# A change to a kernel

A Trainium2 kernel in raw Bass. Each change is traced through the code before it is run; then its result is given, and at the end why.

## The inputs

From the reference program:

~~~python
D_MODEL = 1024
BATCH = 1
SEQ = 256
DEPTH = 4
N_MIXERS = 3
HEAD_DIM = 64
N_HEADS = 12
MIX_WIDTH = N_HEADS * HEAD_DIM
N_MEM = 256
N_MEM_HEADS = 4
MEM_WIDTH = N_MEM_HEADS * HEAD_DIM
ROPE_DIM = HEAD_DIM // 4
ROPE_THETA = 500000.0
POS_OFFSET_RANGE = 8192
IDX_HEADS = 8
IDX_DIM = 64
TOPK_MAX = 256
QBLOCK_A = 64
DIL_PAIRS = ((128, 1), (512, 4), (2048, 16))
B_GROUP_HEADS = 4
B_V_DIM = MIX_WIDTH // B_GROUP_HEADS
MOBA_BLOCK = 256
MOBA_TOPK = 3
QBLOCK_C = 16
D_FF = -(-8 * D_MODEL // (3 * 256)) * 256
ALPHA = (2 * DEPTH) ** 0.25
BETA = (8 * DEPTH) ** -0.25
LN_EPS = 1e-5
WIDTH_A = 3 * MIX_WIDTH + IDX_HEADS * IDX_DIM + IDX_HEADS + IDX_DIM + MEM_WIDTH
WIDTH_BC = 3 * MIX_WIDTH + MEM_WIDTH
DEPTH_2 = 2
RW_HEADS = 8
RW_HEAD = 64
RW_DIM = RW_HEADS * RW_HEAD
RW_LORA_W = 64
RW_LORA_A = 64
RW_LORA_G = 128
RW_SPLITS = [RW_DIM, 2 * RW_DIM, 3 * RW_DIM, 3 * RW_DIM + RW_LORA_W,
             3 * RW_DIM + RW_LORA_W + RW_LORA_A]
SG_GROUPS = 4
SG_CHUNK = 128
def setup_inputs(seed=0):
    out = dict(first_inputs(seed))
    for name, value in second_inputs(seed + 1).items():
        if name != "x":
            out[name + "_2"] = value
    return out
def setup_inputs(seed=0):
    import zlib
    import numpy as np
    out = dict(_drawn_inputs(seed))
    spreads = {}
    factors = {'mem_ln_g': 8.0,
     'mem_ln_b': 5.239,
     'idx_kn_g': 6.04,
     'idx_kn_b': 8.0,
     'rw_w2_2': 8.0,
     'rw_a0_2': 2.786,
     'rw_k_k_2': 6.945,
     'rw_k_a_2': 4.851,
     'rw_gn_g_2': 8.0,
     'rw_gn_b_2': 8.0,
     'sg_ln_g_2': 8.0,
     'sg_ln_b_2': 8.0,
     'mla_q_norm_2': 8.0,
     'mla_kv_norm_2': 8.0,
     'moe_b_group_2': 8.0,
     'moe_b_expert_2': 8.0}
    for name, (base, spread) in spreads.items():
        noise = np.random.default_rng([zlib.crc32(name.encode()), seed]).standard_normal(out[name].shape)
        drawn = base * np.exp(spread * noise) if base else spread * noise
        out[name] = jnp.asarray(drawn.astype(out[name].dtype))
    for name, factor in factors.items():
        out[name] = (out[name] * factor).astype(out[name].dtype)
    return out
~~~

## The kernel

This version passes the check below. Parts that the changes do not touch are left out, as marked.

~~~python
import math
from contextlib import ExitStack, contextmanager
import numpy as np
import concourse.bass as bass
from concourse import mybir
ALU = mybir.AluOpType
ACT = mybir.ActivationFunctionType
AX = mybir.AxisListType
F32 = mybir.dt.float32
I32 = mybir.dt.int32
U32 = mybir.dt.uint32
P = 128
D = 1024
SEQ = 256
NT = SEQ // P
KD = D // P
MASKED = -1.0e30
# ... lines 18 to 45 left out
GROUPS, PER_GROUP = 4, 8
EXPERTS = GROUPS * PER_GROUP
MOE_FF = 512
TOGETHER = 4
ROUNDS = EXPERTS // TOGETHER
PIECES = 6 * TOGETHER
PLACES = P // TOGETHER
COLUMNS = EXPERTS
# ... lines 54 to 62 stand in the diff
FFN_HELD = 3
FIRST_LAYERS = DEPTH
SECOND_LAYERS = DEPTH_2
ROOTS = NT * (1 + 2 * FIRST_LAYERS + len(range(0, FIRST_LAYERS, 3)) + 3 * SECOND_LAYERS
              + 3 * len(range(0, SECOND_LAYERS, 2)) + len(range(1, SECOND_LAYERS, 2)))
# ... lines 68 to 85 left out
def router_const(name):
    lo = ROUTER_CONST + CONST_AT[name][0] - CONST_AT["numbers"][0]
    return slice(lo, lo + CONST_AT[name][1])
# ... lines 89 to 91 left out
        at, n = CONST_AT[name]
# ... lines 93 to 113 left out
    put("numbers", np.tile(np.arange(EXPERTS), (P, 1)))
    put("places", np.tile(np.arange(PLACES), (P, 1)))
# ... lines 116 to 124 left out
    def skip(self, k=1):
        self.n += k
    def next(self, k=1):
        self.n += k
        return self.value()
    def due(self):
        self.n += 1
        return self.turn is not None or self.n > 0
    def value(self):
        if self.turn is None:
            return self.n
        i, per = self.turn
        assert self.n > 0
        return i * per + self.n
@contextmanager
def rounds(eng, count, per):
    first = {t: t.n for t in per}
# ... lines 142 to 151 left out
def build(nc, A, out):
    ctx = ExitStack()
    with ctx:
        def sem(name):
            return ctx.enter_context(nc.semaphore(name))
        def psum(name, banks):
            return ctx.enter_context(nc.psum_tensor(name, [P, banks, 512], F32))
        ring = ctx.enter_context(nc.sbuf_tensor("ring", [P, RING, SLOT], F32))
# ... lines 160 to 163 left out
        ints = ctx.enter_context(nc.sbuf_tensor("ints", [P, 16 + SECOND_LAYERS], U32))
# ... lines 165 to 167 left out
        arena = ctx.enter_context(nc.sbuf_tensor("arena", [P, ARENA], F32))
        def at(offset, *dims):
            n = math.prod(dims)
            assert offset + n <= ARENA, (offset, dims)
            v = arena[:, offset:offset + n]
            if len(dims) == 1:
                return v
            names = "abcde"[:len(dims)]
            return v.rearrange(f"p ({' '.join(names)}) -> p {' '.join(names)}",
                               **dict(zip(names, dims)))
        xT = at(0, KD, SEQ)
        mixT = at(2048, KD, SEQ)
        memT = at(4096, KD, SEQ)
        PROJ = 6144
# ... lines 182 to 188 left out
        ATT = QKT + 21 * SEQ + NT * 512
        S1 = at(ATT, 2, NT, 1, SEQ)
        Pn = at(ATT + 3072, 2, NT, SEQ)
        PT = at(ATT + 4096, 2, NT, SEQ)
# ... lines 193 to 205 left out
        GATE = PROJ
        gates = at(GATE, NT, COLUMNS)
        logits36 = at(GATE + 80, NT, GROUPS + EXPERTS)
        picked = at(GATE + 160, NT, GROUPS, PER_GROUP)
        group_hot = at(GATE + 224, NT, GROUPS)
        group8 = at(GATE + 240, NT, 8)
        top8 = at(GATE + 256, NT, 8)
        router = at(GATE + 272, NT, 16)
        hot = at(GATE + 304, NT, EXPERTS)
        numbers = at(GATE + 368, EXPERTS)
        chosen = at(GATE + 400, NT, COLUMNS)
        place_of = at(GATE + 480, NT, COLUMNS)
        late_gates = at(GATE + 560, NT, EXPERTS)
        most = at(GATE + 624, 8)
        places = at(GATE + 640, PLACES)
        PAIR = GATE + 768
# ... lines 222 to 227 left out
        gathering = at(PAIR + 3840, NT, P)
        gated = at(PAIR + 4096, NT, P)
        moe_sum = at(2048, NT, D)
# ... lines 231 to 238 stand in the diff
        rw_G = at(RW + 2048, RW_HEADS, 4 * P)
# ... lines 240 to 269 left out
        latentT = at(2304, 4, SEQ)
# ... lines 271 to 276 stand in the diff
        bn = small[:, 32:56].rearrange("p (t f) -> p t f", t=NT)
# ... lines 278 to 289 left out
        lin = psum("lin", 4)
        trp = psum("trp", 2)
        sco = psum("sco", 2)
        slot_full = [sem(f"slot_full{s}") for s in range(RING + EXPERT_EXTRA)]
        slots_used = sem("slots_used")
        x_loaded, second_tile_loaded, input_loaded = sem("x_loaded"), sem("second_tile_loaded"), sem("input_loaded")
        proj_done = sem("proj_done")
# ... lines 297 to 312 left out
        selected, selection_used = sem("selected"), sem("selection_used")
        x_ordered = sem("x_ordered")
        pair_out, combined, y_added = sem("pair_out"), sem("combined"), sem("y_added")
        overflow_known = sem("overflow_known")
        rest_loaded = [sem(f"rest_loaded{n}") for n in range(SECOND_LAYERS)]
        rest_gate_up = [sem(f"rest_gate_up{n}") for n in range(SECOND_LAYERS)]
        rest_silu = [sem(f"rest_silu{n}") for n in range(SECOND_LAYERS)]
        rest_hidden = [sem(f"rest_hidden{n}") for n in range(SECOND_LAYERS)]
        rest_output = [sem(f"rest_output{n}") for n in range(SECOND_LAYERS)]
        rest_added = [sem(f"rest_added{n}") for n in range(SECOND_LAYERS)]
        gm_full, gm_done = sem("gm_full"), sem("gm_done")
        vec_for_pe, vec_for_act = sem("vec_for_pe"), sem("vec_for_act")
        act_for_pe, act_for_vec = sem("act_for_pe"), sem("act_for_vec")
        pe_for_act, pe_for_vec = sem("pe_for_act"), sem("pe_for_vec")
# ... lines 327 to 332 left out
        dve_step = sem("dve_step")
        root_asked, root_done = sem("root_asked"), sem("root_done")
        pool_step = sem("pool_step")
# ... lines 336 to 341 stand in the diff
            return [(t, k) for t in range(NT) for k in range(NT) if k <= t or not causal_pair]
        def logit_columns(t, causal_pair):
            lo = t * (P if causal_pair else SEQ)
            return slice(lo, lo + (P * (t + 1) if causal_pair else SEQ))
# ... lines 346 to 349 left out
        def cross_bank(h, b):
            return sco[:, b, 0:SEQ] if h == XA_HEADS - 1 else lin[:, 2 * ((h + 1) % 2) + b, 0:SEQ]
# ... lines 352 to 359 left out
        def _(sp):
            free = Tally(slots_used, ahead=RING)
            place = [0]
            def slot():
                if free.due():
                    sp.wait_ge(slots_used, free.value())
                s = place[0] % RING
                place[0] += 1
                return s
            def load(s, lo, hi, src):
                dst = ring[:, s, lo:hi]
                if len(src.shape) == 3:
                    dst = dst.rearrange("p (k n) -> p k n", k=src.shape[1])
                sp.dma_start(dst, src).then_inc(slot_full[s], 16)
            def load_chunk(w, c, n, per=4):
                K = w.shape[0]
                per = min(per, K // P)
                for k in range(0, K // P, per):
                    load(slot(), 0, per * n,
                         w[k * P:(k + per) * P, c:c + n].rearrange("(k p) n -> p k n", p=P))
# ... lines 380 to 382 left out
            def load_units_out(w):
                def halves(s, u, c):
                    for e in range(2):
                        src = w[384 * u + 192 * e:384 * u + 192 * e + 192, c:c + 512].rearrange("(j r) n -> r j n", r=64)
                        place_at = UNIT_ORDER.index(3 * u) % 4
                        dst = ring[64 * e:64 * e + 64, s, 512 * place_at:512 * (place_at + 3)].rearrange("p (j n) -> p j n", j=3)
# ... lines 389 to 413 left out
            def load_moe(layer):
                s = slot()
                v = ring[:, s, 0:KD * 36].rearrange("p (k n) -> p k n", k=KD)
                for lo, hi, name in ((0, GROUPS, "moe_w_group_2"), (GROUPS, 36, "moe_w_expert_2")):
                    sp.dma_start(v[:, :, lo:hi], A[name][layer].rearrange("(k p) n -> p k n", p=P)).then_inc(slot_full[s], 16)
                load(s, 512, 516, rows(A["moe_b_group_2"][layer]))
# ... lines 420 to 432 stand in the diff
                    for m, src in enumerate((src for part in same_parts for src in part), i * PIECES):
                        s = slots[m]
                        if m >= RING + EXPERT_EXTRA:
                            sp.wait_ge(slots_used, before + m - RING - EXPERT_EXTRA + 1)
                        elif s < RING:
                            sp.wait_ge(slots_used, before + (s - before) % RING - RING + 1)
# ... lines 439 to 444 left out
                with sp.If(overflow):
                    sp.wait_ge(slots_used, place[0])
                    with rounds(sp, EXPERTS, {t_added: 1}) as i:
                        sp.wait_ge(rest_added[layer], t_added.next())
                        for n, src in enumerate(pieces(i, "(k p) n -> p k n")):
                            dst = ring[:, n, :].rearrange("p (k n) -> p k n", k=src.shape[1])
                            sp.dma_start(dst, src).then_inc(rest_loaded[layer], 16)
# ... lines 452 to 489 left out
            for layer in range(SECOND_LAYERS):
# ... lines 491 to 522 left out
                else:
# ... lines 524 to 530 left out
                    for w in (A["mla_wq_b_2"][j], A["mla_wkv_b_2"][j]):
                        for k in range(2):
                            load(slot(), 0, w.shape[1], w[k * P:(k + 1) * P, :])
                    load_linear(A["mla_w_out_2"][j])
                load_ln(A["ln1_g_2"][layer], A["ln1_b_2"][layer])
                if layer == 0:
                    load(slot(), 0, SLOT, A["mem_2"][0].rearrange("(t p) d -> p t d", p=P))
# ... lines 538 to 545 stand in the diff
                load_moe(layer)
                if layer + 1 < SECOND_LAYERS:
                    load_chunk(A["xa_wkv_2"][layer + 1], 0, 512)
# ... lines 549 to 554 left out
        def _(pe):
            full = [Tally(s) for s in slot_full]
            place = [0]
            t_proj = Tally(proj_done, ahead=2)
# ... lines 559 to 571 left out
            t_vec, t_act = Tally(vec_for_pe), Tally(act_for_pe)
            tr_items = [0]
            lin_items = [0]
            pairs_done = [0]
            def slot(loads=1):
                s = place[0] % RING
                place[0] += 1
                pe.wait_ge(slot_full[s], full[s].next(16 * loads))
                return s
# ... lines 581 to 583 left out
            def mm(o, lhsT, rhs, start=True, stop=True):
                return nc.tensor.matmul(o, lhsT, rhs, start=start, stop=stop)
# ... lines 586 to 612 left out
            def even_lin():
                lin_items[0] += lin_items[0] % 2
# ... lines 615 to 643 left out
            def linear_chunk(srcT, K, n, after_each=None):
                kt = K // P
                per = min(4, kt)
                pair = 2 * (lin_items[0] % 2)
                lin_items[0] += 1
                if t_proj.due():
                    pe.wait_ge(proj_done, t_proj.value())
                for k0 in range(0, kt, per):
                    s = slot()
                    w = ring[:, s, 0:per * n].rearrange("p (k n) -> p k n", k=per)
                    for t in range(NT):
                        for k in range(per):
                            last = mm(lin[:, pair + t, 0:n], srcT[:, k0 + k, t * P:(t + 1) * P], w[:, k, :],
                                      start=k0 + k == 0, stop=k0 + k == kt - 1)
                        if t == NT - 1:
                            last.then_inc(slots_used, 1)
                        if after_each is not None:
                            after_each()
# ... lines 662 to 664 left out
            def next_memory_kv(between):
                even_lin()
                pair = 2 * (lin_items[0] % 2)
# ... lines 668 to 679 left out
            def transposes(pieces, free_slots=0):
# ... lines 681 to 684 left out
                for j, src in enumerate(pieces):
# ... lines 686 to 688 left out
                    elif free_slots:
                        ins.then_inc(slots_used, 1)
# ... lines 691 to 703 left out
            def cross_scores(h):
                if t_exp.due():
                    pe.wait_ge(exp_done, t_exp.value())
# ... lines 707 to 711 left out
            def cross_turn(h):
                pe.wait_ge(p_done, t_p.next())
                for t in range(NT):
                    for k in range(NT):
# ... lines 716 to 729 stand in the diff
                pairs_done[0] += count
                def logits(i):
                    j = base + i
                    parts, _, causal_pair = pairs[i]
# ... lines 734 to 756 left out
                def values(i):
                    j = base + i
                    _, v, causal_pair = pairs[i]
                    pe.wait_ge(pair_PT_done, 2 * j + 2)
                    if j >= 2:
                        pe.wait_ge(pair_stored, j - 1)
                    if i == 0 and banks_free is not None:
                        banks_free()
                    bank = lin[:, 2 + j % 2, :]
                    for at_column, weights in ((0, v), (SEQ, None)):
                        for k in range(NT):
                            c = turned_columns(k, causal_pair)
                            lo = at_column + SEQ - (c.stop - c.start)
                            for e in range(2):
                                last = mm(bank[64 * e:64 * e + 64, lo:at_column + SEQ], weights[e][k] if weights else ones[:, :],
                                          pair_PT[j % 2][:, e, c], start=k == 0, stop=k == NT - 1)
                    last.then_inc(pair_summed, 1)
# ... lines 774 to 1058 left out
            def mla():
# ... lines 1060 to 1065 left out
                def columns_of_heads(w, width, first, free_slots=0):
                    for c in range(2):
                        pair = pair_of_banks()
# ... lines 1069 to 1087 left out
                pair = pair_of_banks()
# ... lines 1089 to 1096 left out
                for c in range(2):
                    pair = pair_of_banks()
# ... lines 1099 to 1103 left out
                pe.wait_ge(vec_for_pe, t_vec.next())
# ... lines 1105 to 1114 left out
                first = attend_pairs(pairs)
                output_linear(mixT, stored={b: (pair_stored, first + 1 + b) for b in range(KD)})
            def memory_attention(layer):
                if layer == 0:
                    even_lin()
                    linear_columns(memT, 2, lambda: x_columns(1, 2))
                    linear(memT, D, D)
# ... lines 1122 to 1128 stand in the diff
                    for h in range(2):
                        cross_scores(h)
                linear_columns(xT, 2, None, first_scores)
                first = t_pv.n + 4
                for h in range(0, XA_HEADS, 2):
                    for n in range(2):
                        cross_turn(h + n)
                    if h == 0:
                        pe.wait_ge(proj_done, t_proj.n + 2)
# ... lines 1138 to 1160 stand in the diff
                mm(sco[:, 1, 64:64 + COLUMNS], every, chosen[:, 0, :], stop=False)
                mm(sco[:, 1, 64:64 + COLUMNS], earlier, chosen[:, 1, :], start=False)
                mm(sco[:, 1, 128:128 + COLUMNS], every, chosen[:, 0, :], stop=False)
                mm(sco[:, 1, 128:128 + COLUMNS], every, chosen[:, 1, :], start=False).then_inc(slots_used, 1)
                banks = [tr_items[0] % 2, 1 - tr_items[0] % 2]
# ... lines 1166 to 1172 stand in the diff
                    parts = []
                    for _ in range(TOGETHER):
# ... lines 1175 to 1178 left out
                def gather():
                    pe.wait_ge(selected, t_selected.next())
                    for half in range(2):
                        for k in range(4):
                            for t in range(NT):
                                last = mm(trp[:, banks[half], k * P:(k + 1) * P], moe_x[:, t, half, k, :], gathering[:, t, :],
                                          start=t == 0, stop=t == NT - 1)
                        last.then_inc(tr_full, 1)
                def combine(t):
# ... lines 1188 to 1193 stand in the diff
                for i in range(ROUNDS):
                    pe.wait_ge(tr_done, t_columns.next(2))
                    for gate_or_up in range(2):
                        for half in range(2):
                            parts = expert_parts(4)
                            for k in range(4):
                                for r, wk in zip(expert_rows, parts):
                                    last = mm(sco[r, gate_or_up, :], rowsT[:, 4 * half + k, r], wk[:, k, :],
                                              start=half + k == 0, stop=half == 1 and k == 3)
                                    if k == 3:
                                        last.then_inc(slots_used, 1)
# ... lines 1205 to 1216 left out
                    pe.wait_ge(selected, t_selected.next())
                    for t in range(NT):
                        last = nc.tensor.transpose(trp[:, banks[1], t * P:(t + 1) * P], gated[:, t, :], ident[:, :])
                    last.then_inc(tr_full, 1)
# ... lines 1221 to 1226 stand in the diff
                        for f in range(2):
                            for n in range(2):
                                for r, wd in zip(expert_rows, parts):
                                    last = mm(lin[r, n, :], pair_hT[:, 2 * half + f, r], wd[:, f, n * 512:(n + 1) * 512],
                                              start=half + f == 0, stop=half + f == 2)
                                    if f + n == 2:
                                        last.then_inc(slots_used, 1)
# ... lines 1234 to 1244 left out
                pe.wait_ge(y_added, t_y.n)
# ... lines 1246 to 1404 left out
        def _(act):
# ... lines 1406 to 1415 left out
            def even_lin():
                lin_items[0] += lin_items[0] % 2
            def evacuate_linear(K, N, dst):
                evacuate_chunks(K, chunks_of(N), dst)
# ... lines 1420 to 1435 left out
            def tile_columns(dstT, t):
                for b in range(0, KD, 4):
                    evacuate_transposes(dstT[:, b:b + 4, t * P:(t + 1) * P])
            def columns(dstT):
                for t in range(NT):
                    tile_columns(dstT, t)
# ... lines 1442 to 1595 left out
            def evacuate_columns(dst, chunks, scale=1.0):
                for c in chunks:
                    act.wait_ge(slots_used, used.next(2))
                    pair = 2 * (lin_items[0] % 2)
# ... lines 1600 to 1603 left out
            def mla():
                def evacuate_full(dst, scale=1.0):
                    act.wait_ge(lin_full, t_lin.next())
                    pair = 2 * (lin_items[0] % 2)
# ... lines 1608 to 1612 left out
                    nc.scalar.activation(dst, src, ACT.Copy, scale=scale).then_inc(proj_done, 1)
# ... lines 1614 to 1628 left out
            def memory_attention(layer):
# ... lines 1630 to 1636 stand in the diff
                    cross_exponents(h)
                evacuate_columns(xa_qT, (1,), scale)
                for h in range(0, XA_HEADS, 2):
# ... lines 1640 to 1643 left out
                            cross_exponents(2 + n)
# ... lines 1645 to 1656 stand in the diff
                last.then_inc(act_for_vec, 1)
                banks = [tr_items[0] % 2, 1 - tr_items[0] % 2]
                def gathered():
                    for half in range(2):
                        act.wait_ge(tr_full, t_tr.next())
# ... lines 1662 to 1667 stand in the diff
                    used.skip(2 * TOGETHER)
                    act.wait_ge(tr_full, t_tr.next())
                    nc.scalar.activation(pair_hT.rearrange("p a b -> p (a b)"), trp[:, banks[0], :], ACT.Copy).then_inc(tr_done, 1)
                    act.wait_ge(tr_full, t_tr.next())
                    nc.scalar.activation(spreadT.rearrange("p a b -> p (a b)"), trp[:, banks[1], 0:NT * P], ACT.Copy).then_inc(tr_done, 1)
                    if i + 1 < ROUNDS:
                        gathered()
                    act.wait_ge(slots_used, used.next(2 * TOGETHER))
                    nc.scalar.activation(pair_y, lin[:, 0:2, :].rearrange("p a b -> p (a b)"), ACT.Copy).then_inc(pair_out, 1)
# ... lines 1677 to 1682 stand in the diff
                    with rounds(act, EXPERTS, {t_gate_up: 4}):
                        for f in range(4):
                            act.wait_ge(rest_gate_up[layer], t_gate_up.next())
                            nc.scalar.activation(rest_silu_g, sco[:, 0, 0:SEQ], ACT.Silu).then_inc(rest_silu[layer], 1)
            columns(xT)
            for layer in range(FIRST_LAYERS):
# ... lines 1689 to 1693 left out
                if layer == 0:
                    used.skip(1)
                    columns(memT)
                    act.wait_ge(vec_for_act, t_vec.next())
                    nc.scalar.activation(small[:, 0:32], small[:, 96:128], ACT.Sin).then_inc(act_for_vec, 1)
# ... lines 1699 to 1749 left out
            for layer in range(SECOND_LAYERS):
# ... lines 1751 to 1755 left out
                tile_columns(xT, 0)
                if layer == 0:
                    used.skip(1)
                    columns(memT)
# ... lines 1760 to 1766 stand in the diff
                    evacuate_columns(xa_kT, (0,))
                    used.skip(1)
                    columns(xT)
# ... lines 1770 to 1772 left out
        def _(pool):
# ... lines 1774 to 1782 left out
        def _(dve):
            used = Tally(slots_used)
            t_step = Tally(dve_step)
            t_proj = Tally(proj_done)
            t_act, t_pe = Tally(act_for_vec), Tally(pe_for_vec)
# ... lines 1788 to 1800 left out
            place = [0]
            def passed(n, loads=1):
                for _ in range(n):
                    ring_fill[place[0] % RING] += 16 * loads
                    place[0] += 1
                used.skip(n)
# ... lines 1807 to 2002 left out
            def spread(v, n):
                return v.unsqueeze(2).to_broadcast([P, v.shape[1], n])
# ... lines 2005 to 2022 left out
                def settle(ins):
                    ins.then_inc(dve_step, 1)
                    dve.wait_ge(dve_step, t_step.next())
# ... lines 2026 to 2227 left out
            def mla():
# ... lines 2229 to 2238 left out
                V.tensor_reduce(squares, mla_tmp, AX.X, ALU.add).then_inc(dve_step, 1)
# ... lines 2240 to 2248 left out
                dve.wait_ge(proj_done, t_proj.next())
# ... lines 2250 to 2255 left out
                dve.wait_ge(proj_done, t_proj.next())
# ... lines 2257 to 2260 left out
                        ins.then_inc(dve_step, 1)
                        dve.wait_ge(dve_step, t_step.next())
# ... lines 2263 to 2328 stand in the diff
                    ins = V.scalar_tensor_tensor(norm[:, t, :], e2[:, t, :], 1.0, total[:, t, :], ALU.add, ALU.mult)
                ins.then_inc(dve_step, 1)
                dve.wait_ge(dve_step, t_step.next())
                for t in tiles:
                    ins = V.reciprocal(first[:, t, :], norm[:, t, :])
                ins.then_inc(dve_step, 1)
                dve.wait_ge(dve_step, t_step.next())
                for t in tiles:
# ... lines 2337 to 2374 stand in the diff
                for i in range(ROUNDS):
                    dve.wait_ge(silu_done, t_silu.next())
                    dve.wait_ge(slots_used, used.next(4 * TOGETHER))
# ... lines 2378 to 2381 left out
                    if i == 0:
                        dve.wait_ge(overflow_known, layer + 1)
# ... lines 2384 to 2392 stand in the diff
                add_combined()
                dve.wait_ge(y_added, t_y.next(2))
                t_rest_silu, t_output, t_added = Tally(rest_silu[layer]), Tally(rest_output[layer]), Tally(rest_added[layer])
                with dve.If(overflow):
# ... lines 2397 to 2399 left out
                    with rounds(dve, EXPERTS, {t_rest_silu: 4, t_output: 1, t_added: 1}) as i:
                        for f in range(4):
                            dve.wait_ge(rest_silu[layer], t_rest_silu.next())
                            V.tensor_tensor(rest_hT[:, f, :], rest_silu_g, sco[:, 0, SEQ:2 * SEQ], ALU.mult).then_inc(rest_hidden[layer], 1)
# ... lines 2404 to 2408 left out
                        ins.then_inc(rest_added[layer], 1)
# ... lines 2410 to 2415 stand in the diff
                    for h in range(2):
# ... lines 2417 to 2438 left out
            V.tensor_copy(pos_f, ints[:, 0:NT].bitcast(I32)).then_inc(dve_step, 1)
# ... lines 2440 to 2527 left out
            for layer in range(SECOND_LAYERS):
# ... lines 2529 to 2532 left out
                passed(4)
                add_and_normalise(ALPHA_2)
# ... lines 2535 to 2542 stand in the diff
                moe(layer)
# ... lines 2544 to 2567 left out
~~~

## The check

Each version is built for the chip and then run in the instruction-level simulator with its race detector on. The run must end, and the outputs must be finite and agree with the reference within bounds. A version can fail by a data race, a semaphore race, a deadlock, NaN or inf, wrong values, a read of memory that it has not written, or a refusal by the build. The simulator fills memory that was never written with NaN and refuses most reads of bytes that still belong to an earlier tile.

## Change 1, to the kernel above

~~~diff
--- before.py
+++ after.py
@@ -54,9 +54,9 @@
 RING = 12
 SLOT = 2048
 EXPERT_EXTRA = 6
-def expert_slots(first):
-    early = [(first + s) % RING for s in range(RING - 2)]
-    late = [(first + s) % RING for s in range(RING - 2, RING)]
+def expert_slots(first, held):
+    early = [(first + s) % RING for s in range(RING - held)]
+    late = [(first + s) % RING for s in range(RING - held, RING)]
     cycle = early + [RING + s for s in range(EXPERT_EXTRA)] + late
     return [cycle[m % len(cycle)] for m in range(ROUNDS * PIECES)]
 FFN_UNITS = D_FF // (2 * P)
@@ -231,8 +231,8 @@
         moe_x = at(PAIR + 4352, NT, 2, 4, P)
         EXTRA = PAIR + 4352 + NT * D
         extra = at(EXTRA, EXPERT_EXTRA, SLOT)
-        rest_silu_g = at(EXTRA, SEQ)
-        rest_hT = at(EXTRA + 512, 4, SEQ)
+        rest_silu_g = at(EXTRA + 2 * SLOT, SEQ)
+        rest_hT = at(EXTRA + 2 * SLOT + 512, 4, SEQ)
         p_ab = at(PROJ, NT, AB_IN)
         RW = PROJ + NT * AB_IN
         rwT = at(RW, 4, 4, P)
@@ -271,6 +271,8 @@
         xa_v = at(PROJ, NT, D)
         xa_qT = at(PROJ + 2048, KD, SEQ)
         xa_kT = at(16128, KD, SEQ)
+        xa_late_v = at(PROJ + 2048 + 25 * SEQ, NT, 512)
+        kept_v = x[:, 0, :].rearrange("p (t n) -> p t n", t=NT)
         root_in, root_out, root_power = roots[:, 0:2, :], roots[:, 2:4, :], roots[:, 4, :]
         rope_cos = small[:, 0:16].rearrange("p (t f) -> p t f", t=NT)
         rope_sin = small[:, 16:32].rearrange("p (t f) -> p t f", t=NT)
@@ -336,6 +338,10 @@
         out_written = sem("out_written")
         def slot_rows(s):
             return ring[:, s, :] if s < RING else extra[:, s - RING, :]
+        def values_ahead(layer):
+            return layer + 1 < SECOND_LAYERS
+        def held_slots(layer):
+            return 4 if values_ahead(layer) else 2
         def kind_of(layer):
             return layer % 3
         def key_blocks(causal_pair):
@@ -420,13 +426,15 @@
                 load(s, 516, 548, rows(A["moe_b_expert_2"][layer]))
                 lo, hi = CONST_AT[ROUTER_PARTS[0]][0], sum(CONST_AT[ROUTER_PARTS[-1]])
                 load(s, ROUTER_CONST, ROUTER_CONST + hi - lo, A["consts"][:, lo:hi])
+                if values_ahead(layer):
+                    load_chunk(A["xa_wkv_2"][layer + 1], D + 512, 512)
                 def pieces(e, order):
                     for name in ("moe_w_gate_2", "moe_w_up_2"):
                         for k in range(2):
                             yield A[name][layer, e, k * 512:(k + 1) * 512, :].rearrange(order, p=P)
                     for f in range(2):
                         yield A["moe_w_down_2"][layer, e, f * 256:(f + 1) * 256, :].rearrange(order, p=P)
-                slots = expert_slots(place[0])
+                slots = expert_slots(place[0], held_slots(layer))
                 before = place[0]
                 for i in range(ROUNDS):
                     same_parts = zip(*[pieces(i * TOGETHER + n, "(p k) n -> p k n") for n in range(TOGETHER)])
@@ -538,8 +546,7 @@
                 if layer == 0:
                     load_linear(A["xa_wkv_2"][layer])
                 else:
-                    for c in (D, D + 512):
-                        load_chunk(A["xa_wkv_2"][layer], c, 512)
+                    load_chunk(A["xa_wkv_2"][layer], D, 512)
                 load_linear(A["xa_wq_2"][layer])
                 load_linear(A["xa_wo_2"][layer])
                 load_ln(A["ln2_g_2"][layer], A["ln2_b_2"][layer])
@@ -716,14 +723,17 @@
                         last = nc.tensor.transpose(trp[:, h % 2, k * SEQ + t * P:k * SEQ + (t + 1) * P],
                                                    Pn[:, h % 2, t, k * P:(k + 1) * P], ident[:, :])
                 last.then_inc(pt_full, 1)
-            def cross_values(h):
+            def cross_values(h, layer):
                 pe.wait_ge(pt_done, t_pt.next())
                 for b in range(2):
                     if t_pv.due():
                         pe.wait_ge(pv_done, t_pv.value())
                     for k in range(NT):
-                        last = mm(cross_bank(h, b), xa_v[:, k, 256 * h + P * b:256 * h + P * b + P], PT[:, h % 2, k, :],
-                                  start=k == 0, stop=k == NT - 1)
+                        if layer and h >= 2:
+                            v = xa_late_v[:, k, 256 * (h - 2) + P * b:256 * (h - 2) + P * b + P]
+                        else:
+                            v = xa_v[:, k, 256 * h + P * b:256 * h + P * b + P]
+                        last = mm(cross_bank(h, b), v, PT[:, h % 2, k, :], start=k == 0, stop=k == NT - 1)
                     last.then_inc(pv_full, 1)
             def attend_pairs(pairs, between=None, banks_free=None):
                 base, count = pairs_done[0], len(pairs)
@@ -1122,7 +1132,6 @@
                 else:
                     next_memory_kv(lambda: x_columns(1, 2))
                     pe.wait_ge(y_taken, t_taken.n)
-                    linear_chunk(memT, D, 512)
                 await_transposes()
                 def first_scores():
                     pe.wait_ge(proj_done, t_proj.n + 1)
@@ -1138,23 +1147,43 @@
                         for n in range(2):
                             cross_scores(2 + n)
                     for n in range(2):
-                        cross_values(h + n)
+                        cross_values(h + n, layer)
                 output_linear(mixT, stored={b: (pv_done, first + b + 1) for b in range(KD)})
+            def next_values():
+                even_lin()
+                pair = 2 * (lin_items[0] % 2)
+                lin_items[0] += 1
+                if t_proj.due():
+                    pe.wait_ge(proj_done, t_proj.value())
+                for half in range(2):
+                    w = ring[:, slot(), :].rearrange("p (k n) -> p k n", k=4)
+                    for t in range(NT):
+                        for k in range(4):
+                            ins = mm(lin[:, pair + t, :], memT[:, 4 * half + k, t * P:(t + 1) * P], w[:, k, :],
+                                     start=half + k == 0, stop=half == 1 and k == 3)
+                            if t == 1 and k == 3:
+                                ins.then_inc(slots_used, 1)
+                            yield
             def moe(layer):
                 await_transposes()
                 s = slot(5)
+                values_left = next_values() if values_ahead(layer) else iter(())
+                def values(n):
+                    for _ in range(n):
+                        next(values_left, None)
                 w = ring[:, s, 0:KD * 36].rearrange("p (k n) -> p k n", k=KD)
                 for t in range(NT):
                     if t == 1:
+                        values(4)
                         x_columns(1, 1)
                         await_transposes(1)
-                    o = sco[:, 0, t * 64:t * 64 + 36]
+                    o = sco[:, t, 0:36]
                     for k in range(KD):
                         if t == 1 and k == 4:
                             await_transposes()
                         mm(o, xT[:, k, t * P:(t + 1) * P], w[:, k, :], start=k == 0, stop=False)
-                    last = mm(o, ring[:, s, router_const("one")], ring[:, s, 512:548], start=False)
-                last.then_inc(pe_for_vec, 1)
+                    mm(o, ring[:, s, router_const("one")], ring[:, s, 512:548], start=False).then_inc(pe_for_vec, 1)
+                values(3)
                 pe.wait_ge(vec_for_pe, t_vec.next())
                 earlier, every = ring[:, s, router_const("earlier")], ring[:, s, router_const("all")]
                 mm(sco[:, 1, 0:COLUMNS], earlier, chosen[:, 0, :])
@@ -1166,7 +1195,7 @@
                 t_columns = Tally(tr_done)
                 t_columns.skip(tr_items[0])
                 expert_rows = [slice(n * PLACES, (n + 1) * PLACES) for n in range(TOGETHER)]
-                slots = expert_slots(place[0])
+                slots = expert_slots(place[0], held_slots(layer))
                 place[0] += ROUNDS * PIECES
                 next_slot = iter(slots)
                 def expert_parts(k):
@@ -1188,6 +1217,7 @@
                     for n in range(2):
                         last = mm(lin[:, 2 * (1 - t) + n, :], spreadT[:, t, :], pair_y[:, n * 512:(n + 1) * 512])
                     last.then_inc(combined, 1)
+                values(9)
                 pe.wait_ge(x_ordered, layer + 1)
                 gather()
                 t_y.skip(NT)
@@ -1221,6 +1251,8 @@
                     if i:
                         pe.wait_ge(y_added, t_y.next())
                         t_y.skip(1)
+                    elif values_ahead(layer):
+                        pe.wait_ge(proj_done, t_proj.n + 2)
                     pe.wait_ge(tr_done, t_columns.next())
                     for half in range(2):
                         parts = expert_parts(2)
@@ -1630,7 +1662,7 @@
                 even_lin()
                 if layer == 0:
                     evacuate_columns(xa_kT, range(2))
-                evacuate_linear(D, D, xa_v)
+                evacuate_linear(D, D if layer == 0 else 512, xa_v)
                 scale = (D // XA_HEADS) ** -0.5
                 evacuate_columns(xa_qT, (0,), scale)
                 for h in range(2):
@@ -1645,12 +1677,13 @@
                     for n in range(2):
                         cross_outputs(h + n)
             def moe(layer):
-                used.skip(1)
-                for t in range(NT):
+                for t in range(NT):
+                    tile_columns(xT, t)
                     last = nc.scalar.activation(moe_x[:, t, :, :, :], x[:, t, :].rearrange("p (h f k) -> p h k f", h=2, k=4), ACT.Copy)
                 last.then_inc(x_ordered, 1)
-                act.wait_ge(vec_for_act, t_vec.next())
-                for t in range(NT):
+                used.skip(1)
+                for t in range(NT):
+                    act.wait_ge(vec_for_act, t_vec.next())
                     nc.scalar.activation(hot[:, t, 0:GROUPS], logits36[:, t, 0:GROUPS], ACT.Exp, bias=router[:, t, 8:9],
                                          accum_out=router[:, t, 9:10])
                     last = nc.scalar.activation(router[:, t, 11:12], router[:, t, 10:11], ACT.Exp)
@@ -1662,6 +1695,13 @@
                         nc.scalar.activation(rowsT[:, 4 * half:4 * half + 4, :].rearrange("p a b -> p (a b)"), trp[:, banks[half], :],
                                              ACT.Copy).then_inc(tr_done, 1)
                 gathered()
+                if values_ahead(layer):
+                    even_lin()
+                    act.wait_ge(slots_used, used.next(2))
+                    act.wait_ge(y_added, NT)
+                    lin_items[0] += 1
+                    proj_items[0] += 1
+                    nc.scalar.activation(kept_v, lin[:, 0:2, :], ACT.Copy).then_inc(proj_done, 1)
                 for i in range(ROUNDS):
                     act.wait_ge(slots_used, used.next(2 * TOGETHER))
                     nc.scalar.activation(pair_silu, sco[:, 0, :], ACT.Silu).then_inc(silu_done, 1)
@@ -1677,6 +1717,9 @@
                     if i == 0:
                         act.wait_ge(overflow_known, layer + 1)
                         overflow = act.value_load(ints[0:1, 16 + layer:17 + layer], min_val=0, max_val=1)
+                if values_ahead(layer):
+                    act.wait_ge(proj_done, proj_items[0])
+                    nc.scalar.activation(xa_late_v, kept_v, ACT.Copy).then_inc(act_for_vec, 1)
                 tr_items[0] += 4 * ROUNDS
                 t_gate_up = Tally(rest_gate_up[layer])
                 with act.If(overflow):
@@ -1760,7 +1803,6 @@
                 tile_columns(xT, 1)
                 memory_attention(layer)
                 used.skip(4 + 1)
-                columns(xT)
                 moe(layer)
                 if layer + 1 < SECOND_LAYERS:
                     even_lin()
@@ -2263,66 +2305,39 @@
                 ins.then_inc(vec_for_pe, 1)
                 t_proj.skip(2 + 2 + 2)
                 attend_pairs([causal] * (MLA_HEADS // 2), range(KD))
-            def route():
+            def route(layer):
                 s = own_slot(5)
+                places_known = used.n
+                if values_ahead(layer):
+                    passed(2)
+                    t_proj.skip(1)
                 V.memset(group8, MASKED)
+                V.memset(router, 0.0)
                 V.tensor_copy(numbers, ring[:, s, router_const("numbers")])
                 V.tensor_copy(places, ring[:, s, router_const("places")])
-                dve.wait_ge(pe_for_vec, t_pe.next())
-                V.tensor_copy(logits36, sco[:, 0, 0:128].rearrange("p (t n) -> p t n", t=NT)[:, :, 0:36])
-                V.memset(router, 0.0).then_inc(dve_step, 1)
-                dve.wait_ge(dve_step, t_step.next())
-                V.tensor_copy(group8[:, :, 0:GROUPS], logits36[:, :, 0:GROUPS]).then_inc(dve_step, 1)
-                dve.wait_ge(dve_step, t_step.next())
-                tiles = range(NT)
-                for t in tiles:
-                    ins = V.max(top8[:, t, :], group8[:, t, :])
-                ins.then_inc(dve_step, 1)
-                dve.wait_ge(dve_step, t_step.next())
-                for t in tiles:
+                def settle(ins):
+                    ins.then_inc(dve_step, 1)
+                    dve.wait_ge(dve_step, t_step.next())
+                for t in range(NT):
+                    dve.wait_ge(pe_for_vec, t_pe.next())
+                    V.tensor_copy(group8[:, t, 0:GROUPS], sco[:, t, 0:GROUPS])
+                    settle(V.tensor_copy(logits36[:, t, :], sco[:, t, 0:36]))
+                    settle(V.max(top8[:, t, :], group8[:, t, :]))
                     V.tensor_scalar(router[:, t, 8:9], top8[:, t, 0:1], -1.0, None, ALU.mult)
-                    ins = V.max_index(ints[:, 8 * t:8 * t + 8], top8[:, t, :], group8[:, t, :])
-                ins.then_inc(dve_step, 1)
-                dve.wait_ge(dve_step, t_step.next())
-                for t in tiles:
-                    ins = V.tensor_copy(router[:, t, 0:1], ints[:, 8 * t:8 * t + 1])
-                ins.then_inc(dve_step, 1)
-                dve.wait_ge(dve_step, t_step.next())
-                for t in tiles:
-                    ins = V.tensor_scalar(group_hot[:, t, :], numbers[:, 0:GROUPS], router[:, t, 0:1], 1.0, ALU.is_equal, ALU.subtract)
-                ins.then_inc(dve_step, 1)
-                dve.wait_ge(dve_step, t_step.next())
-                ins = V.tensor_scalar(group_hot, group_hot, -MASKED, None, ALU.mult)
-                ins.then_inc(dve_step, 1)
-                dve.wait_ge(dve_step, t_step.next())
-                for t in tiles:
-                    ins = V.tensor_tensor(picked[:, t, :, :], logits36[:, t, GROUPS:36].rearrange("p (g e) -> p g e", g=GROUPS),
-                                          spread(group_hot[:, t, :], PER_GROUP), ALU.add)
-                ins.then_inc(dve_step, 1)
-                dve.wait_ge(dve_step, t_step.next())
-                experts = [picked[:, t, :, :].rearrange("p g e -> p (g e)") for t in tiles]
-                for t in tiles:
-                    ins = V.max(top8[:, t, :], experts[t])
-                ins.then_inc(dve_step, 1)
-                dve.wait_ge(dve_step, t_step.next())
-                for t in tiles:
-                    ins = V.max_index(ints[:, 8 * t:8 * t + 8], top8[:, t, :], experts[t])
-                ins.then_inc(dve_step, 1)
-                dve.wait_ge(dve_step, t_step.next())
-                for t in tiles:
-                    ins = V.tensor_copy(router[:, t, 0:2], ints[:, 8 * t:8 * t + 2])
-                ins.then_inc(dve_step, 1)
-                for t in tiles:
-                    ins = V.tensor_tensor(router[:, t, 10:11], top8[:, t, 1:2], top8[:, t, 0:1], ALU.subtract)
-                ins.then_inc(vec_for_act, 1)
-                dve.wait_ge(dve_step, t_step.next())
-                for t in tiles:
-                    ins = V.tensor_scalar(chosen[:, t, 0:EXPERTS], numbers, router[:, t, 0:1], None, ALU.is_equal)
-                ins.then_inc(dve_step, 1)
-                dve.wait_ge(dve_step, t_step.next())
-                for t in tiles:
+                    settle(V.max_index(ints[:, 8 * t:8 * t + 8], top8[:, t, :], group8[:, t, :]))
+                    settle(V.tensor_copy(router[:, t, 0:1], ints[:, 8 * t:8 * t + 1]))
+                    settle(V.tensor_scalar(group_hot[:, t, :], numbers[:, 0:GROUPS], router[:, t, 0:1], 1.0, ALU.is_equal, ALU.subtract))
+                    settle(V.scalar_tensor_tensor(picked[:, t, :, :], spread(group_hot[:, t, :], PER_GROUP), -MASKED,
+                                                  logits36[:, t, GROUPS:36].rearrange("p (g e) -> p g e", g=GROUPS), ALU.mult, ALU.add))
+                    experts = picked[:, t, :, :].rearrange("p g e -> p (g e)")
+                    settle(V.max(top8[:, t, :], experts))
+                    V.tensor_tensor(router[:, t, 10:11], top8[:, t, 1:2], top8[:, t, 0:1], ALU.subtract).then_inc(vec_for_act, 1)
+                    settle(V.max_index(ints[:, 8 * t:8 * t + 8], top8[:, t, :], experts))
+                    settle(V.tensor_copy(router[:, t, 0:2], ints[:, 8 * t:8 * t + 2]))
+                    settle(V.tensor_scalar(chosen[:, t, 0:EXPERTS], numbers, router[:, t, 0:1], None, ALU.is_equal))
                     ins = V.scalar_tensor_tensor(chosen[:, t, 0:EXPERTS], numbers, router[:, t, 1:2], chosen[:, t, 0:EXPERTS], ALU.is_equal, ALU.add)
                 ins.then_inc(vec_for_pe, 1)
+                tiles = range(NT)
                 dve.wait_ge(act_for_vec, t_act.next())
                 e2, total, norm, first, second = [router[:, :, c:c + 1] for c in (11, 9, 12, 13, 14)]
                 for t in tiles:
@@ -2337,38 +2352,42 @@
                     ins = V.tensor_tensor(second[:, t, :], first[:, t, :], e2[:, t, :], ALU.mult)
                 ins.then_inc(dve_step, 1)
                 dve.wait_ge(dve_step, t_step.next())
-                for t in tiles:
+                dve.wait_ge(slots_used, places_known)
+                V.tensor_reduce(most[:, 0:1], sco[:, 1, 128:128 + EXPERTS], AX.X, ALU.max)
+                for t in range(NT):
+                    ins = V.tensor_copy(place_of[:, t, :], sco[:, 1, 64 * t:64 * t + COLUMNS])
+                settle(ins)
+            def gate_columns():
+                first, second = [router[:, :, c:c + 1] for c in (13, 14)]
+                for t in range(NT):
                     V.tensor_scalar(hot[:, t, :], numbers, router[:, t, 0:1], first[:, t, :], ALU.is_equal, ALU.mult)
                     ins = V.tensor_scalar(gates[:, t, 0:EXPERTS], numbers, router[:, t, 1:2], second[:, t, :], ALU.is_equal, ALU.mult)
                 ins.then_inc(dve_step, 1)
                 dve.wait_ge(dve_step, t_step.next())
-                for t in tiles:
-                    V.tensor_tensor(gates[:, t, 0:EXPERTS], gates[:, t, 0:EXPERTS], hot[:, t, :], ALU.add)
-                dve.wait_ge(slots_used, used.n)
-                V.tensor_reduce(most[:, 0:1], sco[:, 1, 128:128 + EXPERTS], AX.X, ALU.max)
-                for t in range(NT):
-                    ins = V.tensor_copy(place_of[:, t, :], sco[:, 1, 64 * t:64 * t + COLUMNS])
+                for t in range(NT):
+                    ins = V.tensor_tensor(gates[:, t, 0:EXPERTS], gates[:, t, 0:EXPERTS], hot[:, t, :], ALU.add)
                 ins.then_inc(dve_step, 1)
                 dve.wait_ge(dve_step, t_step.next())
             def check_overflow(layer):
                 V.tensor_scalar(ints[0:1, 16 + layer:17 + layer], most[0:1, 0:1], float(PLACES), None, ALU.is_gt).then_inc(overflow_known, 1)
             def moe(layer):
-                route()
-                def select(first):
-                    for dst, weight in ((gathering, chosen), (gated, gates)):
-                        for t in range(NT):
-                            for j in range(TOGETHER):
-                                column = slice(first + j, first + j + 1)
-                                ins = V.tensor_scalar(dst[:, t, PLACES * j:PLACES * j + PLACES], places, place_of[:, t, column],
-                                                      weight[:, t, column], ALU.is_equal, ALU.mult)
-                        ins.then_inc(selected, 1)
+                route(layer)
+                def select(first, dst, weight):
+                    for t in range(NT):
+                        for j in range(TOGETHER):
+                            column = slice(first + j, first + j + 1)
+                            ins = V.tensor_scalar(dst[:, t, PLACES * j:PLACES * j + PLACES], places, place_of[:, t, column],
+                                                  weight[:, t, column], ALU.is_equal, ALU.mult)
+                    ins.then_inc(selected, 1)
                 def add_combined():
                     for t in (1, 0):
                         dve.wait_ge(combined, t_combined.next())
                         dve.wait_ge(y_added, t_y.next())
                         V.tensor_tensor(moe_sum[:, t, :], moe_sum[:, t, :], lin[:, 2 * (1 - t):2 * (1 - t) + 2, :].rearrange("p a b -> p (a b)"),
                                         ALU.add).then_inc(y_added, 1)
-                select(0)
+                select(0, gathering, chosen)
+                gate_columns()
+                select(0, gated, gates)
                 check_overflow(layer)
                 for t in (1, 0):
                     V.tensor_scalar(moe_sum[:, t, :], x[:, t, :], ALPHA_2, None, ALU.mult).then_inc(y_added, 1)
@@ -2384,9 +2403,10 @@
                         overflow = dve.value_load(ints[0:1, 16 + layer:17 + layer], min_val=0, max_val=1)
                     if i + 1 < ROUNDS:
                         dve.wait_ge(selection_used, t_selection.next())
-                        select((i + 1) * TOGETHER)
+                        select((i + 1) * TOGETHER, gathering, chosen)
+                        select((i + 1) * TOGETHER, gated, gates)
                 t_selection.skip(1)
-                for s in expert_slots(place[0]):
+                for s in expert_slots(place[0], held_slots(layer)):
                     if s < RING:
                         ring_fill[s] += 16
                 place[0] += ROUNDS * PIECES
@@ -2410,6 +2430,7 @@
                     dve.wait_ge(rest_added[layer], t_added.next())
                 if layer + 1 < SECOND_LAYERS:
                     passed(2)
+                    dve.wait_ge(act_for_vec, t_act.next())
                 s = own_slot(2)
                 rstd = []
                 for t in range(NT):
@@ -2535,8 +2556,8 @@
                 if layer == 0:
                     passed(1 + 4)
                     t_proj.skip(2)
-                passed(4 + 4)
-                t_proj.skip(2 + 2)
+                passed(4 + 4 if layer == 0 else 2 + 4)
+                t_proj.skip(2 + 2 if layer == 0 else 1 + 2)
                 cross_attention()
                 passed(4)
                 add_and_normalise(ALPHA_2)
~~~

### Trace

1. The diff, in its order.
   - `expert_slots(first, held)`: the number of late slots becomes a parameter.
   - `rest_silu_g`, `rest_hT` move by `2 * SLOT` inside EXTRA.
   - New views `xa_late_v` (arena) and `kept_v` (over `x[:, 0, :]`); helpers `values_ahead`, `held_slots`.
   - SP `load_moe`: two more ring loads for columns D+512 after the router slot; the next layer then loads only column D.
   - PE: `cross_values` picks `xa_late_v` for h >= 2; one `linear_chunk` is removed; generator `next_values` writes `lin`; `moe` spreads it as `values(4)`, `values(3)`, `values(9)`; logits go to `sco[:, t, 0:36]`; new `proj_done` wait in round 0.
   - ACT: `columns(xT)` merges into `moe`; per-tile `vec_for_act`; copies `lin` to `kept_v`, later to `xa_late_v`.
   - DVE: `route` per tile, `gate_columns`, split `select`, one added `act_for_vec` wait, new skip counts.

2. Slot lists. With `held` = 4, `early` has 8 entries, then 6 extras, then 4 late: a cycle of 18 as before. On SP, `slot()` gives the router P0, and `load_chunk(..., D + 512, 512)` takes K = 1024, per = 4, so P0+1 and P0+2. Then `slots = expert_slots(place[0], ...)` has first = P0+3. Call that a. The held late slots are a+8..a+11, which are P0-1, P0, P0+1, P0+2: the layer-norm slot, the router and both value slots. The wait `before + (s - before) % RING - RING + 1` for a+11 gives `before`, that is, everything before the experts freed. SP's side is sound.

3. Logit banks. Does tile 1's logits write meet the DVE read of tile 0? Tile 0 is in `sco[:, 0]`, tile 1 in `sco[:, 1]`, different banks. The place counts go to `sco[:, 1]` only after `vec_for_pe`, which DVE raises after reading tile 1's logits into `logits36` and `group8`. Closed.

4. `kept_v` overwrites `x[:, 0, :]`. ACT's own `moe_x` copies raise `x_ordered`, PE waits for it before `gather()`, and ACT waits for the `tr_full` of that `gather()` in `gathered()` before it writes `kept_v`. DVE's read `moe_sum = x * ALPHA_2` raises `y_added` once per tile, and ACT waits `act.wait_ge(y_added, NT)`; with layer 0 the only layer ahead, NT = 2 is both tiles. The source `lin[:, 0:2, :]` follows `slots_used`, `used.next(2)`. PE's first write of `lin[r, n]` in round 0 waits `proj_done`. Closed on the printed lines.

5. The generator's yields on PE. Each half yields 2 * 4 = 8 times, 16 in all. `values(4)` runs half 0, t = 0. `values(3)` runs t = 1, k = 0..2. `values(9)` runs the last matmul of half 0, with its `slots_used` increment, then all of half 1. 4 + 3 + 9 = 16, so the work is complete, and the router's release precedes both value releases, matching ring order.

6. When does PE take each slot number? `slot()` stands inside `for half in range(2)`, so it runs only when that half starts. `s = slot(5)` takes P0, and place becomes P0+1. Half 0 takes P0+1 in `values(4)`, and place becomes P0+2. Half 1's `slot()` runs at the ninth `next`, which is inside `values(9)`.

7. What stands between? `slots = expert_slots(place[0], held_slots(layer))` and `place[0] += ROUNDS * PIECES` both come after `values(3)` and before `values(9)`. So PE calls `expert_slots` with first = P0+2 = a-1. Does the late half 1 still find its own slot? ROUNDS * PIECES = 8 * 24 = 192, and 192 % 12 = 0, so `place[0] % RING` is still P0+2: right. The expert list, however, starts one slot earlier than SP's.

8. Does DVE agree with SP? It does `own_slot(5)`, `passed(2)`, then `expert_slots(place[0], ...)` with first a, as SP. PE alone differs. Layer 0 has `values_ahead` true (SECOND_LAYERS = 2), so this path runs. Nothing printed adds one to PE's `place[0]`, and the region from `banks = ...` to the list hides no lines.

9. The lists by hand. SP: pieces 0..7 to a..a+7, 8..13 to the extras, 14..17 to a+8..a+11. PE: pieces 0..7 from a-1..a+6, 8..13 from the same extras, 14..17 from a+7..a+10. PE's piece 0 is slot a-1 = a+11, which SP fills as piece 17; its wait is only `before`, so it arrives. PE's piece 1 is slot a, holding SP's piece 0. Every slot of the first cycle gets filled, so PE does not stop here, but it multiplies by the wrong weights.

10. The second cycle. SP's piece 18 goes to slot a after `sp.wait_ge(slots_used, before + m - RING - EXPERT_EXTRA + 1)` = before + 1. PE raises that count on the last matmul of piece 0 (slot a-1). PE's piece 1 reads slot a and its last matmul, the next in `zip(expert_rows, parts)`, raises before + 2. So the DMA into slot a is ordered after piece 0 only, while the k = 3 matmul of piece 1 still reads slot a. Does `slot_full` order them? It orders the earlier fill before PE's read, not this read before the later write. Nothing printed closes it.

11. The same shift repeats for SP pieces 19, 20, 21: each overwrites a slot whose PE reader is one piece later than the freed count. For piece 21 (slot a+3) PE's piece 4 is in the next group, so its fill wait could also see two DMAs on one semaphore; that follows the step 10 conflict.

12. The end. 192 = 10 * 18 + 12, so PE's piece 180 waits for slot a-1, whose eleventh cycle fill (an SP piece 197) does not exist. SP's next ring load wants piece-181-type releases, so a hang would follow if the run got that far.

13. Weighing. The lagging `place[0]` on PE is certain. Its first effects in time are wrong weights, seen only at the output, and then the unordered DMA write over slot a at the sixth expert-group boundary of the first round or so; the hang comes at the last round. The race detector should meet the write of slot a against PE's read first, so a data race is the forecast.

Verdict before the run: it fails with a data race (chance of passing: 3 in 100).

### Result

The version failed with a data race.

~~~text
RaceCondition: Single-core race (core 0)
WRITE(arena) without proper synchronization with prior op WRITE(arena) which is DVE instruction #996, but this WRITE is only synchronized with DVE instructions through #994.
Prior Instruction I-13657 : DVE Memset wait:S[slot_full8]>=496 out=[dt.float32@arena_set+6384:[[25600, 128], [1, 16]]] mode=Const constant=4048155338 
Current Instruction I-13662 : DVE TensorCopy wait:S[pe_for_vec]>=65 out=[dt.float32@arena_set+6384:[[25600, 128], [1, 4]]] in=[dt.float32@sco_set:[[1024, 128], [1, 4]]] 
~~~

## Trying a fix

Both instructions of the message are on DVE. Offset 6384 is GATE + 240, so `group8`: the prior op, #996, is `V.memset(group8, MASKED)` over 16 columns; the current one copies tile 0's four group logits. DVE is known complete only through #994. The old `V.memset(router, 0.0)` raised `dve_step` and was waited for before that copy; the change dropped this pair, and `pe_for_vec` does not cover the memset. One settled step after the four set-up instructions covers `group8`, `router`, `numbers` and `places`. Steps 6 to 9 also hold: PE builds its expert list from P0+2, SP and DVE from P0+3. Running `values(9)` before the list takes the second value slot first, and only definitions and bookkeeping stand between the two places.

~~~diff
--- before.py
+++ after.py
@@ -1196,4 +1196,5 @@
                 t_columns.skip(tr_items[0])
                 expert_rows = [slice(n * PLACES, (n + 1) * PLACES) for n in range(TOGETHER)]
+                values(9)
                 slots = expert_slots(place[0], held_slots(layer))
                 place[0] += ROUNDS * PIECES
@@ -1218,5 +1219,4 @@
                         last = mm(lin[:, 2 * (1 - t) + n, :], spreadT[:, t, :], pair_y[:, n * 512:(n + 1) * 512])
                     last.then_inc(combined, 1)
-                values(9)
                 pe.wait_ge(x_ordered, layer + 1)
                 gather()
@@ -2315,8 +2315,8 @@
                 V.memset(router, 0.0)
                 V.tensor_copy(numbers, ring[:, s, router_const("numbers")])
-                V.tensor_copy(places, ring[:, s, router_const("places")])
                 def settle(ins):
                     ins.then_inc(dve_step, 1)
                     dve.wait_ge(dve_step, t_step.next())
+                settle(V.tensor_copy(places, ring[:, s, router_const("places")]))
                 for t in range(NT):
                     dve.wait_ge(pe_for_vec, t_pe.next())
~~~

The new `dve_step` wait completes the memsets and both constant copies before any per-tile write, and `t_step` counts it. PE then starts its list at P0+3 like SP and DVE, with the same order of PE instructions as far as printed. No space or other semaphore count changes. The main risk is a further fault that the first one hid, likely in the lifetime of `xa_late_v` beside left-out buffers. Chance of passing: 76 in 100.

The patched version passed the check.

The run confirms that the patched version ends without a race and with right values; it was not run on a chip. Both hunks cure: the `dve_step` wait orders the set-up writes, and PE's expert list starts where SP's and DVE's do. Neither was tested alone. That only definitions and bookkeeping lie between the two places of `values(9)` rests partly on left-out lines. Nothing of the change is given up: the set-up still comes before the `pe_for_vec` wait.

## Why change 1 failed

On DVE a later write must be synchronised with an earlier one of the same bytes, even though both are on one engine; the message applies this rule to two DVE writes. Before the change, the `dve_step` pair on `V.memset(router, 0.0)` protected them.

The second fault has its own rule: every engine must build the slot list from the same first slot. The old PE code had no late `slot()` call between the router's slot and the list.

For the `group8` pair a chip is likely unharmed. The Trainium skill's PSUM page calls VectorE's queue strict FIFO. Its VectorE page found one intervening DVE op enough to remove a stale same-engine read, and three ops stand here. That measurement was of a read after a write, not of two writes.

The trace in hindsight. The forecast of a data race was right, but by a wrong cause: steps 3 and 8 read parts of the `route` hunk, but no step sets the memset of `group8` against the copy into it, so the missing wait was never tested.

Steps 6 to 10 found a second fault that the code supports. It comes later than the first, so the message does not show it, and it was not run alone. It would harm a chip through wrong weights. The patched version lacks it.

Step 13 is false in "at the sixth expert-group boundary". SP's piece 18 waits only for before + 1, which PE raises on its piece 0, within the first group of four.

The hang in step 12 stays open, not run.

To carry over. When a routine on one engine is reordered and a `then_inc` with its wait is dropped, check every earlier write that the wait covered, memsets included, against the next read or write of the same bytes, even on that engine. When a generator takes ring slots late, compare the slot number at each engine's list call.
